# A change to a kernel

A Trainium2 kernel in raw Bass. Each change is traced through the code before it is run; then its result is given, and at the end why.

## The inputs

From the reference program:

~~~python
D_MODEL = 1024
BATCH = 1
SEQ = 512
DEPTH = 2
DEC_BATCH = 8
DEC_SEQ = 16
PAST_LEN = 512
CHUNK = 64
WINDOW = 128
N_WIN_CHUNKS = WINDOW // CHUNK
HEAD_DIM = 64
HEADS_A = 8
KV_HEADS_A = 2
GROUP = HEADS_A // KV_HEADS_A
SWA_SCALE = HEAD_DIM ** -0.5
HEADS_B = 8
Q_LORA = 384
KV_LORA = 128
NOPE_DIM = 64
ROPE_DIM = 32
V_DIM = 64
MLA_SCALE = (NOPE_DIM + ROPE_DIM) ** -0.5
ROPE_THETA = 10000.0
Q_BLOCK = 128
IN_SPLITS = (HEADS_A * HEAD_DIM, KV_HEADS_A * HEAD_DIM, KV_HEADS_A * HEAD_DIM, Q_LORA, KV_LORA, ROPE_DIM)
IN_W = sum(IN_SPLITS)
NUM_BUCKETS = 32
MAX_DIST = 128
D_FF = 2816
CONV_W = 3
ALPHA = (2 * DEPTH) ** 0.25
BETA = (8 * DEPTH) ** -0.25
LN_EPS = 1e-5
RMS_EPS = 1e-6
kernel_name = 'hybrid_swa_mla_convglu_stream_step'
f32 = jnp.float32
_drawn_inputs = setup_inputs
def setup_inputs(seed: int = 0) -> dict:
    key = jax.random.key(seed)
    ks = iter(jax.random.split(key, 32))
    def nrm(shape, scale):
        return jax.random.normal(next(ks), shape, f32) * scale
    L = DEPTH
    return {
        'x_prompt': nrm((BATCH, SEQ, D_MODEL), 1.0),
        'x_sample': nrm((DEC_BATCH, DEC_SEQ, D_MODEL), 1.0),
        'cache_swa_k': nrm((L, DEC_BATCH, WINDOW, KV_HEADS_A, HEAD_DIM), 1.0),
        'cache_swa_v': nrm((L, DEC_BATCH, WINDOW, KV_HEADS_A, HEAD_DIM), 1.0),
        'cache_mla_ckv': nrm((L, DEC_BATCH, PAST_LEN, KV_LORA), 1.0),
        'cache_mla_krope': nrm((L, DEC_BATCH, PAST_LEN, ROPE_DIM), 1.0),
        'state_conv': nrm((L, DEC_BATCH, CONV_W - 1, D_FF), 1.0),
        'rel_bias': nrm((NUM_BUCKETS, HEADS_A), 0.5),
        'w_in': nrm((L, D_MODEL, IN_W), D_MODEL ** -0.5),
        'attn_sinks': nrm((L, HEADS_A), 1.0),
        'q_norm': 1.0 + nrm((L, Q_LORA), 0.02),
        'w_uq': nrm((L, Q_LORA, HEADS_B, NOPE_DIM + ROPE_DIM), Q_LORA ** -0.5),
        'kv_norm': 1.0 + nrm((L, KV_LORA), 0.02),
        'w_uk': nrm((L, KV_LORA, HEADS_B, NOPE_DIM), KV_LORA ** -0.5),
        'w_uv': nrm((L, KV_LORA, HEADS_B, V_DIM), KV_LORA ** -0.5),
        'w_proj_a': nrm((L, HEADS_A * HEAD_DIM, D_MODEL), (HEADS_A * HEAD_DIM) ** -0.5),
        'w_proj_b': nrm((L, HEADS_B * V_DIM, D_MODEL), (HEADS_B * V_DIM) ** -0.5),
        'w_gate': nrm((L, D_MODEL, 2 * D_MODEL), D_MODEL ** -0.5),
        'b_gate': nrm((L, 2 * D_MODEL), 0.02),
        'w_out': nrm((L, D_MODEL, D_MODEL), D_MODEL ** -0.5 * BETA),
        'ln1_g': 1.0 + nrm((L, D_MODEL), 0.02),
        'ln1_b': nrm((L, D_MODEL), 0.02),
        'w_up': nrm((L, D_MODEL, 2 * D_FF), D_MODEL ** -0.5),
        'conv_w': nrm((L, CONV_W, D_FF), CONV_W ** -0.5),
        'conv_b': nrm((L, D_FF), 0.02),
        'w_down': nrm((L, D_FF, D_MODEL), D_FF ** -0.5 * BETA),
        'ln2_g': 1.0 + nrm((L, D_MODEL), 0.02),
        'ln2_b': nrm((L, D_MODEL), 0.02),
    }
def setup_inputs(seed=0):
    import zlib
    import numpy as np
    out = dict(_drawn_inputs(seed))
    spreads = {}
    factors = {'cache_mla_ckv': 2.826,
     'cache_mla_krope': 5.388,
     'rel_bias': 3.221,
     'attn_sinks': 8.0,
     'q_norm': 8.0,
     'kv_norm': 2.977,
     'b_gate': 8.0,
     'conv_b': 8.0}
    for name, (base, spread) in spreads.items():
        noise = np.random.default_rng([zlib.crc32(name.encode()), seed]).standard_normal(out[name].shape)
        drawn = base * np.exp(spread * noise) if base else spread * noise
        out[name] = __import__('jax').numpy.asarray(drawn.astype(out[name].dtype))
    for name, factor in factors.items():
        out[name] = (out[name] * factor).astype(out[name].dtype)
    return out
~~~

## The kernel

This version passes the check below. Parts that the changes do not touch are left out, as marked.

~~~python
from contextlib import ExitStack
import numpy as np
import concourse.bass as bass
from concourse import mybir
F32 = mybir.dt.float32
F32R = mybir.dt.float32r
ALU = mybir.AluOpType
ACT = mybir.ActivationFunctionType
AX = mybir.AxisListType.X
P = 128
DEPTH, D, SEQ, NREQ, TDEC, PAST, CHUNK, WINDOW = 2, 1024, 512, 8, 16, 512, 64, 128
TS = NREQ * TDEC
T = SEQ + TS
HT = T // 2
KD = D // P
HEADS, GROUPS, HD = 8, 2, 64
GH = HEADS // GROUPS
QL, KVL, ROPE, NOPE, VD = 384, 128, 32, 64, 64
KQ = QL // P
DFF, CW = 2816, 3
NF = DFF // P
F1, F2 = 12, 10
BUCKETS = 32
ALPHA = (2 * DEPTH) ** 0.25
SWA_SCALE = HD ** -0.5
MLA_SCALE = (NOPE + ROPE) ** -0.5
LN_EPS, RMS_EPS = 1e-5, 1e-6
NEG = -(2.0 ** 100)
NB = SEQ // P
WB = WINDOW + P
SKEYS = WINDOW + TDEC
BKEYS = PAST + TDEC
REL = 2 * P + WINDOW
PITCH = HEADS * REL
Z_W = [2048, 2048, 1024, 2048, 2048, 2048]
UQ_W = [1536, 1536]
GP_W = [(KD + KD // 2) * P] * 2
SLAB_W = (Z_W + UQ_W + GP_W * KD + [2048] * 4 + [2048] * F1 + [F1 * P] * KD + [2048] * F2 + [F2 * P] * KD)
NS = len(SLAB_W)
S_Z, S_UQ = 0, 6
S_GP = S_UQ + 2
S_OUT = S_GP + 2 * KD
# ... lines 43 to 48 left out
J_NOPE, J_ROPE, J_LAT, J_TOK = 13, 17, 21, 29
J_UV = 33
J_GP = J_UV + 4
J_OUT = J_GP + 4 * KD
J_UP1 = J_OUT + KD + 3
J_DN1 = J_UP1 + 2 * F1
J_UP2 = J_DN1 + KD
J_DN2 = J_UP2 + 2 * F2
NJ = J_DN2 + KD + 3
JC = 3
def before_norm(job0, k):
    return job0 + k + (k >= 2)
J_SHIFT, J_SUM, J_SQUARES = 2, KD + 1, KD + 2
USERS = ([(0, 1), (2, 3), (4, 4), (5, 6), (9, 10), (11, 12), (J_NOPE + 1, J_NOPE + 3), (J_ROPE + 1, J_ROPE + 3)]
         + [(J_GP + 2 * k, J_GP + 2 * k + 1) for k in range(2 * KD)]
         + [(before_norm(J_OUT, 2 * k), before_norm(J_OUT, 2 * k + 1)) for k in range(4)]
         + [(J_UP1 + 2 * k, J_UP1 + 2 * k + 1) for k in range(F1)] + [(J_DN1 + k,) * 2 for k in range(KD)]
         + [(J_UP2 + 2 * k, J_UP2 + 2 * k + 1) for k in range(F2)] + [(before_norm(J_DN2, k),) * 2 for k in range(KD)])
def half_slab(s, half):
    w = SLAB_W[s % NS]
    cut = KD * P if S_GP <= s < S_OUT else w // 2
    return slice(cut, w) if half else slice(0, cut)
V_CW, V_CB, V_BG = 0, CW * NF, (CW + 1) * NF
V_G1 = V_BG + 2 * KD
V_B1, V_G2, V_B2 = V_G1 + KD, V_G1 + 2 * KD, V_G1 + 3 * KD
V_QN = V_G1 + 4 * KD
V_KVN = V_QN + KQ
NV = V_KVN + 1
UNITS = [("Ap", i, g) for i in range(NB) for g in range(GROUPS)] + [("As", r, 0) for r in range(NREQ)]
# ... lines 78 to 82 left out
NU = len(UNITS)
BS_UNIT = [u for u, x in enumerate(UNITS) if x[0] == "Bs"]
AS_LAST = max(u for u, x in enumerate(UNITS) if x[0] == "As")
def build(nc, inp, out):
    ctx = ExitStack()
    with ctx:
        def sb(name, shape, dt=F32):
            return ctx.enter_context(nc.sbuf_tensor(name, shape, dt))
        x_hi = sb("x_hi", [P, KD, T], F32R)
        x_lo = sb("x_lo", [P, KD, T], F32R)
        w_raw = sb("w_raw", [P, 2, 2048])
        w_hi = sb("w_hi", [P, 2, 2048], F32R)
        w_lo = sb("w_lo", [P, 2, 2048], F32R)
        ident = sb("ident", [P, P])
        ones = sb("ones", [P, P])
        mask_q = sb("mask_q", [P, P])
# ... lines 99 to 114 left out
        def place(name, at, shape, dt=F32):
            size = int(np.prod(shape[1:]))
            used[0] = max(used[0], at + size)
            with ExitStack() as s:
                if at:
                    s.enter_context(nc.sbuf_tensor("below_" + name, [P, at], F32))
                return s.enter_context(nc.sbuf_tensor(name, shape, dt))
        TK = 5 * P
# ... lines 123 to 180 left out
        x_in = place("x_in", 16 * T, [P, KD, T])
        res = place("res", 16 * T, [P, KD, T])
# ... lines 183 to 188 left out
        EXT = 2 + SEQ + NREQ * (TDEC + 2)
        NC_ = EXT - 2
# ... lines 191 to 196 left out
        rel_sb = place("rel_sb", 0, [BUCKETS, HEADS * P])
        hot_sb = place("hot_sb", 2 * T, [BUCKETS, REL])
        tab_sb = place("tab_sb", 3 * T, [P, HEADS, REL])
        ctx.enter_context(nc.sbuf_tensor("arena", [P, used[0]], F32))
        ps = ctx.enter_context(nc.psum_tensor("ps", [P, 8, 512], F32))
        def sem(name):
            return ctx.enter_context(nc.semaphore(name))
        raw_loaded = [sem("raw_loaded0"), sem("raw_loaded1")]
        raw_free, whi_ready, wlo_ready = sem("raw_free"), sem("whi_ready"), sem("wlo_ready")
        job_done, job_taken = sem("job_done"), sem("job_taken")
        init_loaded, init_done = sem("init_loaded"), sem("init_done")
        table_done, table_stored, bias_loaded = sem("table_done"), sem("table_stored"), sem("bias_loaded")
        bias_tab, bias_masked = sem("bias_tab"), sem("bias_masked")
        par_loaded = sem("par_loaded")
        sinks_ready = sem("sinks_ready")
        sq_ready, rms_std, cq_scaled, cq_hi_ready, cq_lo_ready = (
            sem("sq_ready"), sem("rms_std"), sem("cq_scaled"), sem("cq_hi_ready"), sem("cq_lo_ready"))
        ckv_ready, kr_ready, qr_ready = sem("ckv_ready"), sem("kr_ready"), sem("qr_ready")
        bs_loaded = sem("bs_loaded")
        scores_done, peak_ready, exp_ready, probs_ready = (
# ... lines 217 to 223 left out
        added_d, added_sq, mean_ready, mean_sq, ln_std, centred, ln_scaled, xn_hi, xn_lo = (
            sem("added_d"), sem("added_sq"), sem("mean_ready"), sem("mean_sq"), sem("ln_std"), sem("centred"),
            sem("ln_scaled"), sem("xn_hi"), sem("xn_lo"))
        ext_ready, conv_ready, gelu_ready, fh_ready, fh_hi_ready, fh_lo_ready = (
            sem("ext_ready"), sem("conv_ready"), sem("gelu_ready"), sem("fh_ready"), sem("fh_hi_ready"),
            sem("fh_lo_ready"))
        ext_clear = sem("ext_clear")
        var_ready = sem("var_ready")
        stored, layer_done = sem("stored"), sem("layer_done")
        settled = sem("settled")
        y_ready = sem("y_ready")
        dve_chain = sem("dve_chain")
        N_STORE = 7
        N_PAR = 10
        table_dram = nc.dram_tensor("bias_table", (P * (PITCH + 1),), F32).ap()
        def halves(ap):
            return ap.rearrange("p (a n) -> p a n", a=2)
        def pair(n, parts=slice(0, P)):
            k = 2 * (n % 4)
            return ps[parts, k:k + 2, 0:HT]
        def flat(bank, n, parts=slice(0, P)):
            return ps[parts, bank:bank + 2, :].rearrange("p a n -> p (a n)")[:, 0:n]
        def settle(eng):
            eng.sem_inc(settled, 1)
        def turned_copy(u, half):
            kind, i, g = UNITS[u]
            b, bank = u % 2, 4 + half
# ... lines 251 to 264 left out
        def row(t, j):
            if isinstance(j, int):
                return t[:, j, :]
            return t[:, bass.ds(j, 1), :].rearrange("p a n -> p (a n)")
        def row4(t, j):
            if isinstance(j, int):
                return t[:, j]
            return t[:, bass.ds(j, 1)].rearrange("p a r n -> p (a r) n")
        block = ctx.enter_context(nc.Block())
        @block.sync
        def _(sp):
            for s in range(2):
                sp.dma_start(w_raw[:, s, 0:SLAB_W[s]], inp["slabs"][s, :, 0:SLAB_W[s]]).then_inc(raw_loaded[s], 16)
            sp.dma_start(x_in[:], inp["x_t"]).then_inc(init_loaded, 16)
            sp.dma_start(ident[:], inp["ident"]).then_inc(init_loaded, 16)
            sp.dma_start(ones[:], inp["ones"]).then_inc(init_loaded, 16)
            sp.dma_start(mask_q[:], inp["mask_q"]).then_inc(init_loaded, 16)
            sp.dma_start(rel_sb[:], inp["rel_bias"]).then_inc(init_loaded, 16)
            sp.dma_start(hot_sb[:], inp["hot"]).then_inc(init_loaded, 16)
            sp.wait_ge(bias_tab, 1)
            sp.dma_start(bass.AP(table_dram.tensor, 0, [[PITCH + 1, P], [1, PITCH]]),
                         tab_sb[:].rearrange("p h n -> p (h n)")).then_inc(table_stored, 16)
            sp.wait_ge(table_stored, 16)
            for h in range(HEADS):
                sp.dma_start(bias_s[h * TDEC:(h + 1) * TDEC, :],
                             bass.AP(table_dram.tensor, h * REL + P - 1, [[PITCH, TDEC], [1, SKEYS]])
                             ).then_inc(bias_loaded, 16)
            with sp.Fori(0, DEPTH) as layer:
                def load_slab(s, slab=None, first=None):
                    sp.wait_ge(raw_free, layer * NS + (s if slab is None else slab) + 1)
                    settle(sp)
                    w = SLAB_W[s % NS]
                    sp.dma_start(w_raw[:, s % 2, 0:w],
                                 inp["slabs"][bass.ds(layer * NS + (s if slab is None else slab), 1), :, 0:w]
                                 .rearrange("a p n -> p (a n)")).then_inc(raw_loaded[s % 2], 16)
                def load_loop(s0, n, per):
                    settle(sp)
                    with sp.Fori(0, n) as i:
                        for k in range(per):
                            load_slab(s0 + k, s0 + k + i * per)
                at = lambda name: inp[name][bass.ds(layer, 1)]
                sp.wait_ge(layer_done, layer + 1)
                settle(sp)
                sp.dma_start(vec[:], at("vec").rearrange("a p n -> p (a n)")).then_inc(par_loaded, 16)
                sp.dma_start(cos_t[:], inp["cos"]).then_inc(par_loaded, 16)
                sp.dma_start(sin_t[:], inp["sin"]).then_inc(par_loaded, 16)
                sp.dma_start(ukp[:], at("ukp").rearrange("a p h n -> p (a h) n")).then_inc(par_loaded, 16)
                sp.dma_start(bias_p[:], bass.AP(table_dram.tensor, P - 1, [[PITCH, P], [REL, HEADS], [1, WB]])
                             ).then_inc(bias_loaded, 16)
                sp.dma_start(uv[:], at("uv").rearrange("a p n -> p (a n)")).then_inc(par_loaded, 16)
                sp.dma_start(sink_p[:], at("sinks").rearrange("a p n -> p (a n)")).then_inc(par_loaded, 16)
                sp.dma_start(sink_s[:], at("sinks_s").rearrange("a p n -> p (a n)")).then_inc(par_loaded, 16)
                sp.dma_start(hist[:], at("hist").rearrange("a p f r c -> p (a f) r c")).then_inc(par_loaded, 16)
                for s in range(2, S_GP):
                    load_slab(s)
                sp.wait_ge(job_taken, layer * NJ + J_LAT + 2)
                settle(sp)
                sp.dma_start(kc_t[:], at("kc_t").rearrange("a p r n -> p (a r) n")).then_inc(par_loaded, 16)
                sp.dma_start(vc[:], at("vc").rearrange("a p r n -> p (a r) n")).then_inc(par_loaded, 16)
                sp.dma_start(out["kc_keep"][bass.ds(layer, 1)].rearrange("a p r n -> p (a r) n"),
                             at("kc_t").rearrange("a p r n -> p (a r) n")[:, :, TDEC:]).then_inc(stored, 16)
                sp.dma_start(out["vc_keep"][bass.ds(layer, 1)].rearrange("a p r n -> p (a r) n"),
                             at("vc").rearrange("a p r n -> p (a r) n")[TDEC:]).then_inc(stored, 16)
                load_slab(S_GP)
                load_slab(S_GP + 1)
                sp.wait_ge(job_taken, layer * NJ + J_VA + 2)
                settle(sp)
                sp.wait_ge(ckv_ready, layer + 1)
                settle(sp)
                sp.wait_ge(kr_ready, layer + 1)
                settle(sp)
                sp.dma_start(out["k"][bass.ds(layer, 1)].rearrange("a p n -> p (a n)"), k_t[:, SEQ - WINDOW:]
                             ).then_inc(stored, 16)
                sp.dma_start(out["v"][bass.ds(layer, 1)].rearrange("a p n -> p (a n)"), v_t[:, SEQ - WINDOW:]
                             ).then_inc(stored, 16)
                sp.dma_start(out["ckv"][bass.ds(layer, 1)].rearrange("a p n -> p (a n)"), ckv_t[:]).then_inc(stored, 16)
                sp.dma_start(out["kr"][bass.ds(layer, 1)].rearrange("a p n -> p (a n)"), kr_r[0:ROPE, :]
                             ).then_inc(stored, 16)
                for r in range(NREQ):
                    sp.wait_ge(scores_done, layer * NU + (AS_LAST if r == 0 else BS_UNIT[r - 1]) + 1)
# ... lines 345 to 359 left out
                load_loop(S_UP1, F1 // 2, 2)
                load_loop(S_DN1, KD // 2, 2)
                load_loop(S_UP2, F2 // 2, 2)
                load_loop(S_DN2, KD // 2, 2)
                load_slab(NS)
                load_slab(NS + 1)
                sp.wait_ge(ext_ready, layer * NF + NF)
                settle(sp)
                sp.dma_start(out["tail"][bass.ds(layer, 1)].rearrange("a p f n -> p (a f) n"), tail[:]).then_inc(stored, 16)
            sp.wait_ge(y_ready, KD)
            sp.dma_start(out["y_t"], res[:]).then_inc(stored, 16)
            sp.wait_ge(stored, 16 * (DEPTH * N_STORE + 1))
        @block.gpsimd
        def _(pool):
            pool.sem_inc(raw_free, 2)
            def low(s, slab, layer=0):
                for half in range(2):
                    c = half_slab(s, half)
                    pool.wait_ge(whi_ready, layer * (2 * NS) + slab * 2 + (half + 1))
                    pool.tensor_tensor(w_lo[:, s % 2, c], w_raw[:, s % 2, c],
                                       w_hi[:, s % 2, c].bitcast(F32), ALU.subtract).then_inc(wlo_ready, 1)
                pool.wait_ge(wlo_ready, layer * (2 * NS) + slab * 2 + 2)
                pool.sem_inc(raw_free, 1)
            low(0, 0)
            low(1, 1)
            with pool.Fori(0, DEPTH) as layer:
                def low_loop(s0, n):
                    with pool.Fori(0, n) as i:
                        for k in range(2):
                            low(s0 + k, s0 + k + i * 2, layer)
                def add_up(which, k):
                    base = (layer * 2 + which)
                    pool.wait_ge(shifted, base * KD + k + 1)
                    if k >= 2:
                        pool.wait_ge(added_d, base * (KD - 2) + k - 1)
                    pool.tensor_tensor(sum_d[:], res[:, 0, :] if k == 1 else sum_d[:], res[:, k, :], ALU.add
                                       ).then_inc(added_d, 1)
                    pool.wait_ge(sq_made, base * KD + k + 1)
                    if k >= 2:
                        pool.wait_ge(added_sq, base * (KD - 2) + k - 1)
                    pool.tensor_tensor(sum_sq[:], sq[:, 0, :] if k == 1 else sum_sq[:], sq[:, k % 2, :], ALU.add
                                       ).then_inc(added_sq, 1)
                for s in range(2, S_GP):
                    low(s, s, layer)
                low_loop(S_GP, KD)
                for k in range(3):
                    low(S_OUT + k, S_OUT + k, layer)
                add_up(0, 1)
                add_up(0, 2)
                low(S_OUT + 3, S_OUT + 3, layer)
                add_up(0, 3)
                add_up(0, 4)
                low(S_UP1, S_UP1, layer)
                add_up(0, 5)
                add_up(0, 6)
                low(S_UP1 + 1, S_UP1 + 1, layer)
                low_loop(S_UP1 + 2, F1 // 2 - 1)
                low_loop(S_DN1, KD // 2)
                low_loop(S_UP2, F2 // 2)
                for k in range(3):
                    low(S_DN2 + k, S_DN2 + k, layer)
                for k in range(1, KD - 1):
                    low(S_DN2 + k + 2, S_DN2 + k + 2, layer)
                    add_up(1, k)
                low(NS + 1, NS + 1, layer)
        @block.scalar
        def _(act):
            A = act.activation
            act.wait_ge(init_loaded, 96)
            for k in range(KD):
                A(x_hi[:, k, :], x_in[:, k, :], ACT.Copy).then_inc(xn_hi, 1)
            for s in range(2):
                act.wait_ge(raw_loaded[s], 16)
                for half in range(2):
                    c = half_slab(s, half)
                    A(w_hi[:, s, c], w_raw[:, s, c], ACT.Copy).then_inc(whi_ready, 1)
            with act.Fori(0, DEPTH) as layer:
                def high(s, i=0, per=0, jper=0, halves_=(0, 1)):
                    slab = s + i * per
                    for half in halves_:
                        act.wait_ge(raw_loaded[s % 2], layer * (NS * 8) + 8 * (slab - s % 2) + 16)
                        act.wait_ge(job_done, layer * NJ + (JC + USERS[s - 2][half] + 1) + i * jper)
                        c = half_slab(s, half)
                        A(w_hi[:, s % 2, c], w_raw[:, s % 2, c], ACT.Copy).then_inc(whi_ready, 1)
                def job(n):
                    act.wait_ge(job_done, layer * NJ + JC + n + 1)
                def taken(n):
                    act.wait_ge(job_taken, layer * NJ + n + 2)
# ... lines 448 to 458 left out
                for k in range(KQ):
                    act.wait_ge(cq_scaled, layer * KQ + k + 1)
                    A(cq_hi[:, k, :], cqz[:, k, :], ACT.Copy).then_inc(cq_hi_ready, 1)
                for s in range(5, S_GP + 2):
                    high(s)
# ... lines 464 to 489 left out
                def turned_half(u):
                    kind, i, g = UNITS[u]
                    b = u % 2
                    act.wait_ge(turned, layer * NU + u + 1)
                    if u >= 2:
                        act.wait_ge(out_done, layer * NU + u - 1)
                    A(*turned_copy(u, 0), ACT.Copy).then_inc(turned_act, 1)
                exps(0)
                exps(1)
# ... lines 499 to 503 left out
                for k in range(4):
                    if k == 0:
                        act.wait_ge(out_taken, layer * NU + NU)
                    A(ya_hi[:, k, :], y_a[:, k, :], ACT.Copy).then_inc(ya_hi_ready, 1)
                for k in range(4):
                    job(J_UV + k)
                    A(halves(yb_hi[:, k, :]), pair(J_UV + k), ACT.Copy).then_inc(yb_hi_ready, 1)
                def mix(j, ahead):
                    act.wait_ge(job_taken, layer * NJ + J_GP + 4 * j + 1)
                    act.wait_ge(job_done, layer * NJ + JC + J_GP + 4 * j + 1)
                    A(halves(gate_a[:]), pair(J_GP), ACT.Sigmoid, bias=vec[:, bass.ds(V_BG + j, 1)]
                      ).then_inc(gates_ready, 1)
                    ahead(0)
                    act.wait_ge(job_done, layer * NJ + JC + J_GP + 4 * j + 3)
                    A(halves(gate_b[:]), pair(J_GP + 2), ACT.Sigmoid, bias=vec[:, bass.ds(V_BG + KD + j, 1)]
                      ).then_inc(gates_ready, 1)
                    ahead(1)
                    act.wait_ge(mixed, layer * KD + j + 1)
                    A(row(h_hi, j), mix_a[:], ACT.Copy).then_inc(h_hi_ready, 1)
                with act.Fori(0, KD - 1) as j:
                    mix(j, lambda k: high(S_GP + 2 + k, j, 2, 4))
                mix(KD - 1, lambda k: high(S_OUT + k))
                def shift(which, job0):
                    act.wait_ge(job_done, layer * NJ + JC + job0 + J_SHIFT + 1)
                    A(halves(mean[:]), pair(job0 + J_SHIFT), ACT.Copy, scale=-1.0 / P).then_inc(shift_ready, 1)
                def square(which, k):
                    base = layer * 2 + which
                    act.wait_ge(shifted, base * KD + k + 1)
                    if k >= 2:
                        act.wait_ge(added_sq, base * (KD - 2) + max(k - 2, 1))
                    A(sq[:, k % 2, :], res[:, k, :], ACT.Square).then_inc(sq_made, 1)
                def norm(which, job0, v_beta, ahead):
                    base = layer * 2 + which
                    act.wait_ge(shifted, base * KD + KD)
                    act.wait_ge(job_done, layer * NJ + JC + job0 + J_SUM + 1)
                    A(halves(mean[:]), pair(job0 + J_SUM), ACT.Copy, scale=-1.0 / D).then_inc(mean_ready, 1)
                    act.wait_ge(mean_ready, base + 1)
                    act.wait_ge(added_sq, base * (KD - 2) + KD - 2)
# ... lines 542 to 560 left out
                def feed(j, k, jj, job0, n_first, ahead):
# ... lines 562 to 578 left out
                    act.wait_ge(fh_ready, layer * NF + j + 2)
                    A(row(hf_hi, jj), f_h[:], ACT.Copy).then_inc(fh_hi_ready, 1)
                def feed_half(f0, nf, s0, job0, after):
                    with act.Fori(0, nf // 2 - 1) as i:
                        for k in range(2):
                            feed(i * 2 + (f0 + k), k, i * 2 + k, job0 + 2 * k, job0, lambda k, h: high(s0 + 2 + k, i, 2, 4, h))
                    for k in range(2):
                        feed(f0 + nf - 2 + k, k, nf - 2 + k, job0 + 2 * k, job0, lambda k, h: high(after + k, halves_=h))
                def down_half(s0, after):
                    with act.Fori(0, KD // 2 - 1) as i:
                        for k in range(2):
                            high(s0 + 2 + k, i, 2, 2)
                    high(after)
                    high(after + 1)
# ... lines 593 to 607 left out
        def _(dve):
            chained = [0]
            def link(ins):
                chained[0] += 1
                ins.then_inc(dve_chain, 1)
                dve.wait_ge(dve_chain, chained[0])
            def restart():
                dve.sem_clear(dve_chain)
                chained[0] = 0
            TT, TSC, STT = dve.tensor_tensor, dve.tensor_scalar, dve.scalar_tensor_tensor
            dve.sem_inc(job_taken, 1)
            dve.sem_inc(layer_done, 1)
            dve.sem_inc(conv_ready, 1)
            dve.sem_inc(fh_ready, 1)
            for k in range(KD):
                dve.wait_ge(xn_hi, k + 1)
                TT(x_lo[:, k, :], x_in[:, k, :], x_hi[:, k, :].bitcast(F32), ALU.subtract).then_inc(xn_lo, 1)
            dve.wait_ge(table_done, 1)
            dve.tensor_copy(tab_sb[:], ps[:, :, 0:REL]).then_inc(bias_tab, 1)
            with dve.Fori(0, DEPTH) as layer:
                restart()
                def job(n):
                    dve.wait_ge(job_done, layer * NJ + JC + n + 1)
                def take(n, to, src=None):
                    job(n)
                    dve.tensor_copy(to, pair(n) if src is None else src).then_inc(job_taken, 1)
                dve.wait_ge(bias_loaded, layer * 16 + 16 * (HEADS + 1))
                dve.memset(bias_p[0:CHUNK, :, WB - CHUNK:], NEG).then_inc(bias_masked, 1)
                dve.memset(bias_p[CHUNK:, :, 0:CHUNK], NEG).then_inc(bias_masked, 1)
                dve.wait_ge(par_loaded, layer * (16 * N_PAR) + 16 * (N_PAR - 2))
                TSC(nsink_p[:], sink_p[:], -1.0, None, ALU.mult).then_inc(sinks_ready, 1)
                TSC(nsink_s[:], sink_s[:], -1.0, None, ALU.mult).then_inc(sinks_ready, 1)
# ... lines 640 to 649 left out
                ins.then_inc(kr_ready, 1)
                def take_queries(n, to, streams):
                    job(n)
                    src = pair(n)
                    dve.tensor_copy(to[:, 0:HT], src[:, 0, :])
                    dve.tensor_copy(to[:, HT:SEQ], src[:, 1, 0:SEQ - HT])
                    src = src[:, 1, SEQ - HT:]
                    dve.tensor_copy(streams, src.rearrange("p (c r t) -> p c r t", c=streams.shape[1], t=TDEC)
                                    ).then_inc(job_taken, 1)
                def streams_a(t):
                    return q_a[:, :, SEQ:].rearrange("p c (r t n) -> p c r t n", r=2, t=GH)[:, :, :, t, :]
# ... lines 661 to 671 left out
                for k in range(KQ):
                    dve.wait_ge(cq_hi_ready, layer * KQ + k + 1)
                    TT(cq_lo[:, k, :], cqz[:, k, :], cq_hi[:, k, :].bitcast(F32), ALU.subtract).then_inc(cq_lo_ready, 1)
                dve.wait_ge(cq_lo_ready, layer * KQ + KQ)
                for t in range(2):
# ... lines 677 to 681 left out
                for k in range(2):
                    job(J_ROPE + 2 * k)
                    TT(halves(cqz[:, 0, :]), pair(J_ROPE + 2 * k), halves(cos_t[:]), ALU.mult).then_inc(job_taken, 1)
                    job(J_ROPE + 2 * k + 1)
                    TT(halves(cqz[:, 1, :]), pair(J_ROPE + 2 * k + 1), halves(sin_t[:]), ALU.mult).then_inc(job_taken, 1)
                    dve.wait_ge(job_taken, layer * NJ + J_ROPE + 2 * k + 3)
                    link(TT(q_r[:, k, :], cqz[:, 0, :], cqz[:, 1, :], ALU.add))
                    for q in range(4):
# ... lines 690 to 700 left out
                def peaks(u):
# ... lines 702 to 706 left out
                    if kind == "Ap":
# ... lines 708 to 712 left out
                        link(STT(st_nm[:, b, :], st_mx[:, b, :], -1.0, nsink_p[:, g * GH:(g + 1) * GH], ALU.mult, ALU.min))
                        TT(st_d[:, b, :], st_nm[:, b, :], sink_p[:, g * GH:(g + 1) * GH], ALU.add).then_inc(peak_ready, 1)
                    elif kind == "As":
                        pr = probs[:, b, 0:SKEYS]
                        link(STT(pr, ps[:, 2 * b, 0:SKEYS], SWA_SCALE, bias_s[:], ALU.mult, ALU.add))
                        link(dve.tensor_reduce(st_mx[:, b, 0:1], pr, AX, ALU.max))
                        link(STT(st_nm[:, b, 0:1], st_mx[:, b, 0:1], -1.0, nsink_s[:], ALU.mult, ALU.min))
                        TT(st_d[:, b, 0:1], st_nm[:, b, 0:1], sink_s[:], ALU.add).then_inc(peak_ready, 1)
                    else:
                        if kind == "Bp":
# ... lines 723 to 741 left out
                def turned_half(u):
                    dve.wait_ge(turned, layer * NU + u + 1)
                    if u >= 2:
                        dve.wait_ge(out_done, layer * NU + u - 1)
                    dve.tensor_copy(*turned_copy(u, 1)).then_inc(turned_dve, 1)
# ... lines 747 to 797 left out
                def residual(n, k, j, n_loop):
                    dve.wait_ge(job_done, layer * NJ + JC + n_loop + j + 1)
                    r = row(res, j)
                    STT(halves(r), halves(row(x_hi, j).bitcast(F32)), ALPHA, pair(n + k), ALU.mult, ALU.add
                        ).then_inc(job_taken, 1)
                    dve.wait_ge(job_taken, layer * NJ + n_loop + j + 2)
                    STT(r, row(x_lo, j).bitcast(F32), ALPHA, r, ALU.mult, ALU.add).then_inc(res_ready, 1)
                def take_shift(which, job0):
                    base = layer * 2 + which
                    dve.wait_ge(job_taken, layer * NJ + job0 + J_SHIFT + 1)
                    dve.wait_ge(shift_ready, base + 1)
                    dve.sem_inc(job_taken, 1)
                    for k in range(2):
                        TT(res[:, k, :], res[:, k, :], mean[:], ALU.add).then_inc(shifted, 1)
                def last_sum(which, n, k):
                    job(n)
                    TT(halves(res[:, k, :]), pair(n), halves(res[:, k, :]), ALU.add).then_inc(shifted, 1)
                    dve.wait_ge(shifted, (layer * 2 + which) * KD + k + 1)
                    dve.sem_inc(job_taken, 1)
                def norm(which, job0, v_gain, v_beta):
                    base = layer * 2 + which
                    def centre(k):
                        TT(res[:, k, :], res[:, k, :], mean[:], ALU.add).then_inc(centred, 1)
                    def low(k):
                        dve.wait_ge(xn_hi, base * KD + (KD + k + 1))
                        STT(x_lo[:, k, :], res[:, k, :], vec[:, v_beta + k:v_beta + k + 1], x_hi[:, k, :].bitcast(F32),
                            ALU.add, ALU.subtract).then_inc(xn_lo, 1)
                    dve.wait_ge(mean_ready, base + 1)
                    dve.sem_inc(job_taken, 1)
# ... lines 827 to 864 left out
                def feed(j, jj, job0, n_first):
# ... lines 866 to 882 left out
                    dve.wait_ge(fh_hi_ready, layer * NF + j + 1)
                    TT(row(hf_lo, jj), f_h[:], row(hf_hi, jj).bitcast(F32), ALU.subtract).then_inc(fh_lo_ready, 1)
                    dve.wait_ge(fh_lo_ready, layer * NF + j + 1)
                def feed_half(f0, nf, job0):
                    settle(dve)
                    with dve.Fori(0, nf // 2) as i:
                        restart()
                        for k in range(2):
                            feed(i * 2 + (f0 + k), i * 2 + k, job0 + 2 * k, job0)
# ... lines 892 to 911 left out
                            take_shift(1, J_DN2)
                    else:
                        link(TT(r, r, mean[:], ALU.add))
                        last_sum(1, n, k)
                restart()
                norm(1, J_DN2, V_G2, V_B2)
                dve.wait_ge(xn_lo, layer * (2 * KD) + 3 * KD)
                dve.wait_ge(stored, layer * (16 * N_STORE) + 16 * N_STORE)
                dve.sem_inc(layer_done, 1)
            dve.wait_ge(xn_lo, KD + DEPTH * 2 * KD)
            for k in range(KD):
                TT(res[:, k, :], x_hi[:, k, :].bitcast(F32), x_lo[:, k, :].bitcast(F32), ALU.add).then_inc(y_ready, 1)
        @block.tensor
        def _(pe):
            MM = pe.matmul
            pe.sem_inc(job_done, JC)
            pe.wait_ge(init_loaded, 96)
            for h in range(HEADS):
                ins = MM(ps[:, h, 0:REL], rel_sb[:, h * P:(h + 1) * P], hot_sb[:], start=True, stop=True)
            ins.then_inc(table_done, 1)
            pe.wait_ge(bias_tab, 1)
            with pe.Fori(0, DEPTH) as layer:
                def start_job(n, i=0, per=0):
                    if n >= 4:
                        pe.wait_ge(job_taken, layer * NJ + (n - 3 + 1) + i * per)
                    else:
                        pe.wait_ge(job_taken, layer * NJ + 1)
                def weights(s, half, i=0, sper=0):
                    pe.wait_ge(whi_ready, layer * (2 * NS) + (2 * s + half + 1) + i * (2 * sper))
                    pe.wait_ge(wlo_ready, layer * (2 * NS) + (2 * s + half + 1) + i * (2 * sper))
                def dense(n, s, tile0, tiles, hi, lo, part=None, i=0, jper=0, sper=0, ready=None):
                    start_job(n, i, jper)
# ... lines 944 to 958 left out
                def full(n, lhs, rhs, first=True, last=True, out_=None):
                    out_ = pair(n) if out_ is None else out_
                    for a in range(2):
                        ins = MM(out_[:, a, :], lhs, rhs[:, a * HT:(a + 1) * HT], start=first, stop=last)
                    return ins
                def four(n, s, before):
                    for k in range(4):
                        start_job(n + k)
                    for t in range(KD):
                        pe.wait_ge(xn_lo, before + t + 1)
                        for j in range(4):
                            slot = j // 2
# ... lines 971 to 980 left out
                                ins.then_inc(job_done, 1)
                def z(n, s, tile0, part):
                    dense(n, s, tile0, KD, x_hi, x_lo, part)
                four(0, 0, layer * (2 * KD))
                z(4, 2, 0, 2)
                z(5, 3, 0, 0)
                z(6, 3, KD, 1)
                for n, tiles in ((J_SCQ, range(KQ)), (J_SCKV, [KQ])):
                    start_job(n)
                    pe.wait_ge(sq_ready, layer * (KQ + 1) + tiles[-1] + 1)
                    for k in tiles:
                        ins = full(n, ones[:], cq_sq[:, k, :], k == tiles[0], k == tiles[-1])
                    ins.then_inc(job_done, 1)
                z(9, 4, 0, 0)
                z(10, 4, KD, 1)
                z(11, 5, 0, 0)
                z(12, 5, KD, 1)
                pe.wait_ge(cq_lo_ready, layer * KQ + KQ)
                for k in range(4):
                    dense(J_NOPE + k, S_UQ, KQ * k, KQ, cq_hi, cq_lo, {0: 0, 2: 1}.get(k))
                for k in range(4):
                    dense(J_ROPE + k, S_UQ + 1, KQ * k, KQ, cq_hi, cq_lo, {0: 0, 2: 1}.get(k))
                pe.wait_ge(par_loaded, layer * (16 * N_PAR) + 16 * (N_PAR - 2))
                for h in range(HEADS):
                    n = J_LAT + h
                    start_job(n)
                    if h % 2 == 0:
                        pe.wait_ge(job_taken, layer * NJ + J_NOPE + h // 2 + 2)
                    full(n, ukp[:, h, :], q_nope[:, h // 2, :]).then_inc(job_done, 1)
                pe.wait_ge(ckv_ready, layer + 1)
# ... lines 1011 to 1023 left out
                def scores(u):
                    kind, i, g = UNITS[u]
                    b = u % 2
                    bank = 2 * b
                    if u >= 2:
                        pe.wait_ge(probs_ready, layer * NU + u - 1)
                    if kind == "Ap":
                        gp = slice(g * HD, (g + 1) * HD)
                        n = P if i == 0 else WB
                        k0 = (i + 1) * P - n
                        sc = ps[:, bank:bank + 2, :]
                        for t in range(GH):
                            ins = MM(sc[:, t // 2, (t % 2) * WB:(t % 2) * WB + n], q_a[gp, t, i * P:(i + 1) * P],
                                     k_t[gp, k0:k0 + n], start=True, stop=True)
                    elif kind == "As":
                        settle(pe)
                        s0 = SEQ + i * TDEC
                        for gg in range(GROUPS):
                            gp = slice(gg * HD, (gg + 1) * HD)
                            lhs = q_a[gp, i // 2, SEQ + (i % 2) * GH * TDEC:SEQ + (i % 2 + 1) * GH * TDEC]
                            MM(ps[gp, bank, 0:WINDOW], lhs, kc_t[gp, i, :], start=True, stop=True)
                            ins = MM(ps[gp, bank, WINDOW:SKEYS], lhs, k_t[gp, s0:s0 + TDEC], start=True, stop=True)
                    elif kind == "Bp":
                        n = (i + 1) * P
                        for k in range(2):
                            h = 2 * g + k
                            hp = slice(32 * (h % 4), 32 * (h % 4) + 32)
                            sc = ps[:, bank + k, 0:n]
                            MM(sc, q_lat[:, h, i * P:(i + 1) * P], ckv_t[:, 0:n], start=True, stop=False)
                            MM(sc[:, n - CHUNK:], mask_q[:], ones[:, 0:CHUNK], start=False, stop=False)
                            ins = MM(sc, q_r[hp, h // 4, i * P:(i + 1) * P], kr_r[hp, 0:n], start=False, stop=True)
                    else:
                        s0 = SEQ + i * TDEC
                        pe.wait_ge(bs_loaded, layer * (48 * NREQ) + 48 * (i + 1))
                        for to, lat, rot in ((ps[:, bank, 0:PAST], ckvc_t[:], krc_t[:]),
                                             (ps[:, bank + 1, 0:TDEC], ckv_t[:, s0:s0 + TDEC], kr_r[0:ROPE, s0:s0 + TDEC])):
                            MM(to, q_lat[:, i, SEQ:], lat, start=True, stop=False)
                            ins = MM(to, q_rs[:, i, :, :].rearrange("p h n -> p (h n)"), rot, start=False, stop=True)
                    ins.then_inc(scores_done, 1)
                def turn(u):
# ... lines 1064 to 1069 left out
                    pr = probs[:, b, :]
                    def tr(half, c, src, n=P):
                        return pe.transpose(ps[0:n, 4 + half, c:c + P], src, ident[:])
                    if kind == "Ap":
# ... lines 1074 to 1113 left out
                    else:
                        for k in range(PAST // P):
                            MM(o[:, 0:P], ckvc[:, i % 2, k * P:(k + 1) * P], pt[:, k * P:(k + 1) * P],
                               start=k == 0, stop=False)
                        ins = MM(o[:, 0:P], ckv_new[:, i, :], pt[0:TDEC, PAST:PAST + P], start=False, stop=True)
                    ins.then_inc(out_done, 1)
                pe.wait_ge(job_taken, layer * NJ + J_UV + 1)
                pe.wait_ge(kr_ready, layer + 1)
                pe.wait_ge(qr_ready, layer * 2 + 2)
                pe.wait_ge(par_loaded, layer * (16 * N_PAR) + 16 * N_PAR)
                scores(0)
                scores(1)
                for u in range(NU):
                    turn(u)
                    if u + 2 < NU:
                        scores(u + 2)
                    values(u)
                pe.wait_ge(out_taken, layer * NU + NU)
                for k in range(4):
# ... lines 1133 to 1152 left out
                def sums(which, job0, k):
                    base = layer * 2 + which
                    if k == 1:
                        start_job(job0 + J_SHIFT)
                        pe.wait_ge(first_ready, base + 1)
                        full(job0 + J_SHIFT, ones[:], res[:, 0, :]).then_inc(job_done, 1)
                    if k == KD - 1:
                        for n, added, rest, made, last in (
# ... lines 1161 to 1165 left out
                            pe.wait_ge(made, base * KD + KD)
                            full(n, ones[:], last, False, True).then_inc(job_done, 1)
                for k in range(KD):
                    dense(before_norm(J_OUT, k), S_OUT + k // 2, (k % 2) * KD, KD, h_hi, h_lo, k % 2,
                          ready=(lambda t: pe.wait_ge(h_lo_ready, layer * KD + t + 1)) if k == 0 else None)
                    sums(0, J_OUT, k)
                def up_half(s0, job0, n):
                    settle(pe)
                    with pe.Fori(0, n) as i:
                        for k in range(2):
                            g = dict(i=i, jper=4, sper=2)
                            dense(job0 + 2 * k, s0 + k, 0, KD, x_hi, x_lo, 0, **g)
                            dense(job0 + 2 * k + 1, s0 + k, KD, KD, x_hi, x_lo, 1, **g)
                def rows(t, f0):
                    pe.wait_ge(fh_lo_ready, layer * NF + (f0 + t + 1))
                def down_half(s0, job0, nf):
                    settle(pe)
                    with pe.Fori(0, 2) as i:
                        for k in range(4):
                            dense(job0 + k, s0 + k, 0, nf, hf_hi, hf_lo, 2, i=i, jper=4, sper=4,
                                  ready=(lambda t: rows(t, 0)) if k == 0 else None)
# ... lines 1187 to 1194 left out
def tiles_of(w, cols):
    w = w[:, cols]
    return w.reshape(w.shape[0] // P, P, w.shape[1]).transpose(1, 0, 2).reshape(P, -1)
# ... lines 1198 to 1209 left out
    def slab(*parts):
        x = np.concatenate(parts, 1)
        out.append(np.concatenate([x, np.zeros((P, 2048 - x.shape[1]), x.dtype)], 1))
# ... lines 1213 to 1231 left out
def rows_of(v):
    return v.reshape(-1, P).T
def constants():
    f = np.float32
    pos = np.concatenate([np.arange(SEQ), np.tile(PAST + np.arange(TDEC), NREQ)]).astype(f)
    half = ROPE // 2
# ... lines 1238 to 1248 left out
    hot = (np.arange(BUCKETS)[:, None] == bucket[None, :]).astype(f)
    mask_q = np.zeros((P, P), f)
    mask_q[0, :CHUNK] = NEG
    return {
        "cos": np.tile(np.concatenate([cos, cos]), (4, 1)), "sin": np.tile(np.concatenate([-sin, sin]), (4, 1)),
        "hot": hot, "mask_q": mask_q, "ident": np.eye(P, dtype=f), "ones": np.ones((P, P), f),
    }
OUTS = {
# ... lines 1257 to 1260 left out
def kernel(x_prompt, x_sample, cache_swa_k, cache_swa_v, cache_mla_ckv, cache_mla_krope, state_conv,
# ... lines 1262 to 1266 left out
    L = range(DEPTH)
# ... lines 1268 to 1293 left out
    inp = {k[3:]: nc.dram_tensor(k, v.shape, mybir.dt.from_np(v.dtype), kind="ExternalInput").ap()
           for k, v in arrays.items()}
    out = {k: nc.dram_tensor("out_" + k, v, F32, kind="ExternalOutput").ap() for k, v in OUTS.items()}
# ... lines 1297 to 1304 left out
    def window(keep, new):
        new = new[:, WINDOW:].reshape(DEPTH, NREQ, TDEC, P)
        return np.concatenate([keep, new], 2).reshape(DEPTH, NREQ, WINDOW, GROUPS, HD)
# ... lines 1308 to 1313 left out
~~~

## The check

Each version is built for the chip and then run in the instruction-level simulator with its race detector on. The run must end, and the outputs must be finite and agree with the reference within bounds. A version can fail by a data race, a semaphore race, a deadlock, NaN or inf, wrong values, a read of memory that it has not written, or a refusal by the build. The simulator fills memory that was never written with NaN and refuses most reads of bytes that still belong to an earlier tile. The race detector takes semaphore waits and drains, with what follows from them, as order. Queue order serves between TensorE's matmuls and transposes, except in the row-tile case below; on another engine it does not order a compute instruction's write after an earlier compute instruction's read, whatever the distance. It also counts as data races, when nothing orders them, two engines on one PSUM bank and 32-partition quadrant, reads included; two matmuls from different row tiles of one tiling mode into one bank and quadrant; and two Pool instructions in which different Q7 cores both read or both write the same 16 partitions, the cores being counted from each operand's start partition. A wait on an engine's compute instruction covers its earlier compute instructions. Most reads of SBUF or PSUM bytes last written under another tensor's name are refused, padding included.

## Change 1, to the kernel above

~~~diff
--- before.py
+++ after.py
@@ -204,7 +204,8 @@
         raw_loaded = [sem("raw_loaded0"), sem("raw_loaded1")]
         raw_free, whi_ready, wlo_ready = sem("raw_free"), sem("whi_ready"), sem("wlo_ready")
         job_done, job_taken = sem("job_done"), sem("job_taken")
-        init_loaded, init_done = sem("init_loaded"), sem("init_done")
+        table_loaded, consts_loaded = sem("table_loaded"), sem("consts_loaded")
+        x_loaded = [sem("x_loaded%d" % k) for k in range(KD // 2)]
         table_done, table_stored, bias_loaded = sem("table_done"), sem("table_stored"), sem("bias_loaded")
         bias_tab, bias_masked = sem("bias_tab"), sem("bias_masked")
         par_loaded = sem("par_loaded")
@@ -273,14 +274,14 @@
         block = ctx.enter_context(nc.Block())
         @block.sync
         def _(sp):
-            for s in range(2):
-                sp.dma_start(w_raw[:, s, 0:SLAB_W[s]], inp["slabs"][s, :, 0:SLAB_W[s]]).then_inc(raw_loaded[s], 16)
-            sp.dma_start(x_in[:], inp["x_t"]).then_inc(init_loaded, 16)
-            sp.dma_start(ident[:], inp["ident"]).then_inc(init_loaded, 16)
-            sp.dma_start(ones[:], inp["ones"]).then_inc(init_loaded, 16)
-            sp.dma_start(mask_q[:], inp["mask_q"]).then_inc(init_loaded, 16)
-            sp.dma_start(rel_sb[:], inp["rel_bias"]).then_inc(init_loaded, 16)
-            sp.dma_start(hot_sb[:], inp["hot"]).then_inc(init_loaded, 16)
+            sp.dma_start(rel_sb[:], inp["rel_bias"]).then_inc(table_loaded, 16)
+            sp.dma_start(hot_sb[:], inp["hot"]).then_inc(table_loaded, 16)
+            for k in range(KD // 2):
+                sp.dma_start(x_in[:, 2 * k:2 * k + 2, :], inp["x_t"][:, 2 * k:2 * k + 2, :]).then_inc(x_loaded[k], 16)
+                if k < 2:
+                    sp.dma_start(w_raw[:, k, 0:SLAB_W[k]], inp["slabs"][k, :, 0:SLAB_W[k]]).then_inc(raw_loaded[k], 16)
+            for to, name in ((ident, "ident"), (ones, "ones"), (mask_q, "mask_q")):
+                sp.dma_start(to[:], inp[name]).then_inc(consts_loaded, 16)
             sp.wait_ge(bias_tab, 1)
             sp.dma_start(bass.AP(table_dram.tensor, 0, [[PITCH + 1, P], [1, PITCH]]),
                          tab_sb[:].rearrange("p h n -> p (h n)")).then_inc(table_stored, 16)
@@ -304,6 +305,7 @@
                             load_slab(s0 + k, s0 + k + i * per)
                 at = lambda name: inp[name][bass.ds(layer, 1)]
                 sp.wait_ge(layer_done, layer + 1)
+                sp.wait_ge(xn_lo, layer * (2 * KD) + KD)
                 settle(sp)
                 sp.dma_start(vec[:], at("vec").rearrange("a p n -> p (a n)")).then_inc(par_loaded, 16)
                 sp.dma_start(cos_t[:], inp["cos"]).then_inc(par_loaded, 16)
@@ -315,7 +317,7 @@
                 sp.dma_start(sink_p[:], at("sinks").rearrange("a p n -> p (a n)")).then_inc(par_loaded, 16)
                 sp.dma_start(sink_s[:], at("sinks_s").rearrange("a p n -> p (a n)")).then_inc(par_loaded, 16)
                 sp.dma_start(hist[:], at("hist").rearrange("a p f r c -> p (a f) r c")).then_inc(par_loaded, 16)
-                for s in range(2, S_GP):
+                for s in range(2, S_GP + 2):
                     load_slab(s)
                 sp.wait_ge(job_taken, layer * NJ + J_LAT + 2)
                 settle(sp)
@@ -325,8 +327,6 @@
                              at("kc_t").rearrange("a p r n -> p (a r) n")[:, :, TDEC:]).then_inc(stored, 16)
                 sp.dma_start(out["vc_keep"][bass.ds(layer, 1)].rearrange("a p r n -> p (a r) n"),
                              at("vc").rearrange("a p r n -> p (a r) n")[TDEC:]).then_inc(stored, 16)
-                load_slab(S_GP)
-                load_slab(S_GP + 1)
                 sp.wait_ge(job_taken, layer * NJ + J_VA + 2)
                 settle(sp)
                 sp.wait_ge(ckv_ready, layer + 1)
@@ -366,9 +366,10 @@
                 sp.wait_ge(ext_ready, layer * NF + NF)
                 settle(sp)
                 sp.dma_start(out["tail"][bass.ds(layer, 1)].rearrange("a p f n -> p (a f) n"), tail[:]).then_inc(stored, 16)
-            sp.wait_ge(y_ready, KD)
-            sp.dma_start(out["y_t"], res[:]).then_inc(stored, 16)
-            sp.wait_ge(stored, 16 * (DEPTH * N_STORE + 1))
+            for k in range(KD):
+                sp.wait_ge(y_ready, k + 1)
+                sp.dma_start(out["y_t"][:, k, :], res[:, k, :]).then_inc(stored, 16)
+            sp.wait_ge(stored, 16 * (DEPTH * N_STORE + KD))
         @block.gpsimd
         def _(pool):
             pool.sem_inc(raw_free, 2)
@@ -422,17 +423,22 @@
                     low(S_DN2 + k + 2, S_DN2 + k + 2, layer)
                     add_up(1, k)
                 low(NS + 1, NS + 1, layer)
+            for k in range(KD):
+                pool.wait_ge(xn_lo, KD + (DEPTH * 2 - 1) * KD + k + 1)
+                pool.tensor_tensor(res[:, k, :], x_hi[:, k, :].bitcast(F32), x_lo[:, k, :].bitcast(F32), ALU.add
+                                   ).then_inc(y_ready, 1)
         @block.scalar
         def _(act):
             A = act.activation
-            act.wait_ge(init_loaded, 96)
             for k in range(KD):
+                act.wait_ge(x_loaded[k // 2], 16)
                 A(x_hi[:, k, :], x_in[:, k, :], ACT.Copy).then_inc(xn_hi, 1)
-            for s in range(2):
-                act.wait_ge(raw_loaded[s], 16)
-                for half in range(2):
-                    c = half_slab(s, half)
-                    A(w_hi[:, s, c], w_raw[:, s, c], ACT.Copy).then_inc(whi_ready, 1)
+                if k in (1, 3):
+                    s = k // 2
+                    act.wait_ge(raw_loaded[s], 16)
+                    for half in range(2):
+                        c = half_slab(s, half)
+                        A(w_hi[:, s, c], w_raw[:, s, c], ACT.Copy).then_inc(whi_ready, 1)
             with act.Fori(0, DEPTH) as layer:
                 def high(s, i=0, per=0, jper=0, halves_=(0, 1)):
                     slab = s + i * per
@@ -619,11 +625,11 @@
             dve.sem_inc(layer_done, 1)
             dve.sem_inc(conv_ready, 1)
             dve.sem_inc(fh_ready, 1)
+            dve.wait_ge(table_done, 1)
+            dve.tensor_copy(tab_sb[:], ps[:, :, 0:REL]).then_inc(bias_tab, 1)
             for k in range(KD):
                 dve.wait_ge(xn_hi, k + 1)
                 TT(x_lo[:, k, :], x_in[:, k, :], x_hi[:, k, :].bitcast(F32), ALU.subtract).then_inc(xn_lo, 1)
-            dve.wait_ge(table_done, 1)
-            dve.tensor_copy(tab_sb[:], ps[:, :, 0:REL]).then_inc(bias_tab, 1)
             with dve.Fori(0, DEPTH) as layer:
                 restart()
                 def job(n):
@@ -918,14 +924,11 @@
                 dve.wait_ge(xn_lo, layer * (2 * KD) + 3 * KD)
                 dve.wait_ge(stored, layer * (16 * N_STORE) + 16 * N_STORE)
                 dve.sem_inc(layer_done, 1)
-            dve.wait_ge(xn_lo, KD + DEPTH * 2 * KD)
-            for k in range(KD):
-                TT(res[:, k, :], x_hi[:, k, :].bitcast(F32), x_lo[:, k, :].bitcast(F32), ALU.add).then_inc(y_ready, 1)
         @block.tensor
         def _(pe):
             MM = pe.matmul
             pe.sem_inc(job_done, JC)
-            pe.wait_ge(init_loaded, 96)
+            pe.wait_ge(table_loaded, 32)
             for h in range(HEADS):
                 ins = MM(ps[:, h, 0:REL], rel_sb[:, h * P:(h + 1) * P], hot_sb[:], start=True, stop=True)
             ins.then_inc(table_done, 1)
@@ -987,6 +990,7 @@
                 z(6, 3, KD, 1)
                 for n, tiles in ((J_SCQ, range(KQ)), (J_SCKV, [KQ])):
                     start_job(n)
+                    pe.wait_ge(consts_loaded, 48)
                     pe.wait_ge(sq_ready, layer * (KQ + 1) + tiles[-1] + 1)
                     for k in tiles:
                         ins = full(n, ones[:], cq_sq[:, k, :], k == tiles[0], k == tiles[-1])
@@ -1036,6 +1040,8 @@
                             ins = MM(sc[:, t // 2, (t % 2) * WB:(t % 2) * WB + n], q_a[gp, t, i * P:(i + 1) * P],
                                      k_t[gp, k0:k0 + n], start=True, stop=True)
                     elif kind == "As":
+                        if i == 0:
+                            pe.wait_ge(par_loaded, layer * (16 * N_PAR) + 16 * N_PAR)
                         settle(pe)
                         s0 = SEQ + i * TDEC
                         for gg in range(GROUPS):
@@ -1120,7 +1126,6 @@
                 pe.wait_ge(job_taken, layer * NJ + J_UV + 1)
                 pe.wait_ge(kr_ready, layer + 1)
                 pe.wait_ge(qr_ready, layer * 2 + 2)
-                pe.wait_ge(par_loaded, layer * (16 * N_PAR) + 16 * N_PAR)
                 scores(0)
                 scores(1)
                 for u in range(NU):
~~~

### Trace

1. Hunks in order.
- a. `init_loaded`/`init_done` are replaced by `table_loaded`, `consts_loaded`, `x_loaded[0..3]`.
- b. SP prologue is reordered: `rel_sb`, `hot_sb`, then `x_in` in four pairs with slabs 0 and 1 between them, then `ident`/`ones`/`mask_q`.
- c. SP adds a wait on `xn_lo` before the parameter loads.
- d, e. `load_slab(S_GP)` and `load_slab(S_GP+1)` move ahead of the `kc_t`/`vc` loads.
- f. The `y_t` store is split into 8 DMAs on `stored`, and the final count changes.
- g. The final `res = x_hi + x_lo` moves to Pool, with a wait on `xn_lo` per k.
- h. ACT prologue waits per `x_loaded` and interleaves the `w_hi` copies.
- i. DVE `tab_sb` copy moves ahead of the `x_lo` loop.
- j. The DVE final block is removed.
- k. PE waits `table_loaded` 32.
- l. PE waits `consts_loaded` 48 before the `ones` matmuls.
- m, n. The full `par_loaded` wait moves from before `scores(0)` to the first "As" unit.

2. Prologue loads. Each new semaphore is waited at its full total: 32, 48, and 16 for each `x_loaded`. No partial count is used. DVE reads `x_in[:, k]` after `xn_hi >= k+1`, which follows ACT's `x_loaded[k//2]` wait. The first `ones` read, `full(n, ones[:], cq_sq...)`, is behind `consts_loaded`, and `ident` and `mask_q` are read later on the PE queue. `four` and `dense` are partly left out; ahead of the `consts_loaded` wait their printed operands are weights and `x_hi`/`x_lo`. No printed line uses `init_done`. `whi_ready` still counts 1, 2 for slab 0 and 3, 4 for slab 1.

3. Aliasing in the prologue. T = 640. `tab_sb` spans 1920 to 1920+3072 = 4992 words, and `x_in` starts at 10240, so they are disjoint. Previously `bias_tab` came after DVE's reads of `x_in`, which covered them for SP's parameter DMAs. Now `sp.wait_ge(xn_lo, layer*16+8)` covers them. In layer 0 it waits for 8, which also covers ACT's reads through `xn_hi`. In layer 1 it waits for 24, and DVE already waited for 24 before `layer_done`. PE previously had all of `x_lo` through `bias_tab`. Now `four` waits `xn_lo >= before+t+1` for t up to 7 before its jobs finish, so the takes that follow are also behind it.

4. Moved slab loads, deadlock question. S_GP = 8. `load_slab(8)` needs `raw_free >= 9`, which is 2 plus 7 lows, so `low(6)` must be done. `load_slab(9)` needs `low(7)`. `high(6)` and `high(7)` wait on the users of slabs 4 and 5, jobs 9 to 12, which of the `par_loaded` loads need only the first eight. Those loads are issued earlier. ACT's `for s in range(5, S_GP + 2): high(s)` already sat before the attention code. PE's wait for 128 on `par_loaded` still cannot be met by the `kc_t`/`vc` increments, since those stay behind `job_taken >= J_LAT+2`. No cycle forms.

5. Moved `par_loaded` wait. `kc_t` is first read in "As" i = 0, right after the new wait for 160 (320 in layer 1). The "Ap" scores read `q_a` and `k_t` only. `values` is partly left out; `vc` is indexed by request, and any "As" `values(u)` follows `scores(u)` on PE. On the printed lines the read of `kc_t` is ordered.

6. Pool's final block, reads. The wait is 8 + 3·8 + k + 1 = 33 to 40. `xn_lo` reaches 8 after the prologue and gains 8 per norm, so the last norm gives 33 to 40, matching the old constant 8 + 32 = 40. `low(k)` on DVE follows `xn_hi` and writes `x_lo[:, k]` with the increment attached, so both Pool inputs are complete. All operands are SBUF and start at partition 0, so each Q7 core stays on its own 16 partitions.

7. Pool's final block, write of `res[:, k]`. Earlier readers are DVE's `low(k)` and all earlier DVE work (covered by the wait), ACT's `x_hi` producer (covered through `xn_hi`), and PE's sums (covered through `mean_ready` and the norm chain). Pool's own `add_up(1, k)` reads `res[:, 0..6]`. It increments `added_d`, which the printed shape of `sums` lists as `added`, although the wait lines are left out. `add_up` also waits on `added_d` before each next trip. ACT's `act.wait_ge(added_sq, base*6+6)` covers the last Pool instruction of `add_up(1, 6)` and its earlier ones, and that precedes `xn_hi`. The write-after-read is ordered.

8. `stored`: can different increments meet DVE's wait? DVE ends each layer with `dve.wait_ge(stored, layer*112 + 112)`, so layer 1 waits for 224. The seven stores per layer are `kc_keep`, `vc_keep`, `k`, `v`, `ckv`, `kr` and `tail`. In the old code `y_ready` came from DVE instructions issued after that wait. The `y_t` DMA, which is the increment past 224, was therefore ordered after the wait, and only the 14 layer stores could meet it.

9. In the new code `y_ready` 1 comes from Pool once `xn_lo >= 33`, while DVE is still inside `norm(1, ...)` with `low(1)` to `low(7)` ahead. SP then issues `y_t[:, 0]` with `.then_inc(stored, 16)`. SP's chain since issuing the `tail` store is `y_ready` only; it never waits on `stored` before the y stores, and nothing it waits on follows DVE's `stored` wait. So the increments from 224 upward, up to seven or eight DMAs, are unordered with `dve.wait_ge(stored, 224)`. The Trainium skill, "DMA: Bandwidth & Descriptors", states that completion is not FIFO per issuing engine, and that with two DMAs in flight on one semaphore the later one's completions can fill the count before the earlier one has landed. Nothing shows `tail` of layer 1 complete before `y_t[:, 0]` is issued, so 224 can be made from 13 layer stores plus one y store. This is a wait that different increments can meet, and the missing order holds on every schedule.

10. Consequence for data. After that wait DVE only increments `layer_done` to 3, which nobody waits for. SP's final wait is 16·(14+8) = 352, the full total, so the outputs are complete. The values stay right; the fault lies in the semaphore alone. In layer 0 the wait for 112 is still closed, because layer 1's stores sit behind `sp.wait_ge(layer_done, 2)`.

11. Split store. SP reads `res[:, k]` after `y_ready >= k+1`, incremented only by Pool. The eight DRAM slices are disjoint, and their last dimension is a contiguous run of 640 words.

12. Weighing. The prologue, the slab reorder and the moved `par_loaded` wait close on printed lines, with a residual risk of a data race in unseen arena placements. The one fault shown is the y stores incrementing `stored` unordered with DVE's wait for 224 in the last layer. The forecast is a semaphore race at the end of layer 1.

Verdict before the run: it fails with a semaphore race (chance of passing: 27 in 100).

### Result

The version failed with a data race.

~~~text
RaceCondition: Single-core race (core 0)
WRITE(w_hi) without proper synchronization with prior op READ(w_hi) which is PE instruction #584, but this WRITE is only synchronized with PE instructions through #580.
Prior Instruction I-5181 :  PE Matmult out=[dt.float32@ps_set+3584:[[4096, 128], [1, 320]]] in=[dt.float32r@cq_lo_set+320:[[1920, 128], [1, 320]], dt.float32r@w_hi_set+768:[[4096, 128], [1, 128]]] start_tensor_calc=False stop_tensor_calc=False tile_size=(128, 128) tile_position=(0, 0) 
Current Instruction I-1362 : ACT Activation wait:S[job_done]>=R[Activation_tmp_1359] out=[dt.float32r@w_hi_set:[[4096, 128], [1, 1024]]] in=[dt.float32@w_raw_set:[[4096, 128], [1, 1024]], 0, 1, 0] func=ActivationFunctionType.Copy  update:S[whi_ready]++1
~~~

## Trying a fix

ACT's I-1362 writes `w_hi` words 0 to 1023: `half_slab` half 0 of slab 8, `S_GP`, cut at `KD * P`. The prior op, PE #584, reads `w_hi` from 768, tile `KQ * 2` of slab 6, in job `J_NOPE + 2`. Slab 6 is cut at 768, so `USERS[6]` makes half 0 wait only for `J_NOPE + 1`. Formerly `load_slab(S_GP)` stood behind `job_taken` for `J_LAT`; moving it removed that cover. The repair must order half 0 after `J_NOPE + 2`. Raising the `USERS` entry does so and keeps the early load. Slab 9 over slab 7 has the same slip at `J_ROPE + 2`. The y stores also increment `stored` unordered with DVE's wait for 224, as step 9 found; they need a semaphore of their own.

~~~diff
--- before.py
+++ after.py
@@ -60,5 +60,5 @@
     return job0 + k + (k >= 2)
 J_SHIFT, J_SUM, J_SQUARES = 2, KD + 1, KD + 2
-USERS = ([(0, 1), (2, 3), (4, 4), (5, 6), (9, 10), (11, 12), (J_NOPE + 1, J_NOPE + 3), (J_ROPE + 1, J_ROPE + 3)]
+USERS = ([(0, 1), (2, 3), (4, 4), (5, 6), (9, 10), (11, 12), (J_NOPE + 2, J_NOPE + 3), (J_ROPE + 2, J_ROPE + 3)]
          + [(J_GP + 2 * k, J_GP + 2 * k + 1) for k in range(2 * KD)]
          + [(before_norm(J_OUT, 2 * k), before_norm(J_OUT, 2 * k + 1)) for k in range(4)]
@@ -231,5 +231,5 @@
         ext_clear = sem("ext_clear")
         var_ready = sem("var_ready")
-        stored, layer_done = sem("stored"), sem("layer_done")
+        stored, layer_done, y_stored = sem("stored"), sem("layer_done"), sem("y_stored")
         settled = sem("settled")
         y_ready = sem("y_ready")
@@ -369,6 +369,7 @@
             for k in range(KD):
                 sp.wait_ge(y_ready, k + 1)
-                sp.dma_start(out["y_t"][:, k, :], res[:, k, :]).then_inc(stored, 16)
-            sp.wait_ge(stored, 16 * (DEPTH * N_STORE + KD))
+                sp.dma_start(out["y_t"][:, k, :], res[:, k, :]).then_inc(y_stored, 16)
+            sp.wait_ge(stored, 16 * (DEPTH * N_STORE))
+            sp.wait_ge(y_stored, 16 * KD)
         @block.gpsimd
         def _(pool):
~~~

Half 0 of slabs 8 and 9 now follows every job that reads words 0 to 1023, and Pool's `w_lo` writes follow through `whi_ready`. Half 1 already waits for a later job, so no new deadlock is likely. `stored` now gets only its 14 layer stores, 224 in all, and the y stores are waited for at 128. The remaining risk is another order that the moved loads or Pool's final block lost in left-out lines. Chance of passing: 77 in 100.

The patched version passed the check.

The run confirms that the patched version passes the check; it was not run on a chip. The patch cures the race: half 0 of slabs 8 and 9 waits one job longer, for the last job that reads words 0 to 1023, and the early loads stay. The `USERS` entry for slab 9 and the separate `y_stored` were in the same run, so neither is proven to be needed for a pass.

## Why change 1 failed

The rule comes from the message: an engine's write needs a wait covering another engine's last earlier read of the words that it overwrites. Before the change, `sp.wait_ge(job_taken, layer * NJ + J_LAT + 2)`, 23 in layer 0, meant that job 21 was taken before slab 8 was loaded, and `high(8)` waits on `raw_loaded`.

For `stored`, an increment that a wait does not count must be ordered after the wait or after the increments counted. The Trainium skill, "Trainium Architecture — The Big Picture", states that engines synchronize only through semaphores, so on a chip job 15 could multiply by slab 8's weights.

The trace in hindsight. Step 4 visited the right hunk but posed only the "deadlock question" and ended "No cycle forms." It followed `high(6)` and `high(7)`, never `high(8)` and `high(9)`, whose loads moved. It did not ask what the `job_taken` wait of 23 ordered besides `kc_t` and `vc`. Setting `UQ_W` = 1536 (cut 768) beside the cut of 1024 in `half_slab` for `S_GP <= s < S_OUT`, with `KQ * k` = 6 for job 15, would have shown columns 768:1024 uncovered by job 14.

Step 12's claim that "the slab reorder" closes on printed lines is false. Step 12's forecast of a semaphore race at the end of layer 1 missed as well, and the data race lay in printed lines, not in "unseen arena placements". The counts in steps 3, 6 and 8 hold. The `stored` fault of step 9 follows from the code, and the patched version does not have it. It lies at the end of layer 1, later than this race; whether the check reports it alone was not run.

To carry over. When a load into a rotating weight slot is moved ahead of a wait, list what that wait ordered through the load's semaphore. Then compare the columns the next slab's copy writes with the columns each job of the old slab reads, especially where the two slabs are cut at different widths.
